# A change to a kernel

A Trainium2 kernel in raw Bass. Each change is traced through the code before it is run; then its result is given, and at the end why.

## The inputs

From the reference program:

~~~python
D_MODEL = 1024
BATCH = 1
SEQ = 1024
DEPTH = 2
DEC_BATCH = 8
DEC_SEQ = 4
PAST_LEN = 2048
PAGE_SIZE = 128
N_A_LAYERS = DEPTH // 2
N_B_LAYERS = DEPTH - N_A_LAYERS
SSM_GROUP = 16
SSM_GROUPS = D_MODEL // SSM_GROUP
SSM_STATE = 64
DT_MIN = 1e-3
DT_MAX = 1e-1
HEAD_DIM = 64
HEADS_PER_BRANCH = D_MODEL // HEAD_DIM
KV_HEADS_PER_BRANCH = 4
Q_PER_KV = HEADS_PER_BRANCH // KV_HEADS_PER_BRANCH
BRANCHES = ((128, 1), (512, 4), (2048, 16))
N_BRANCH = len(BRANCHES)
Q_WIDTH = N_BRANCH * HEADS_PER_BRANCH * HEAD_DIM
KV_WIDTH = N_BRANCH * 2 * KV_HEADS_PER_BRANCH * HEAD_DIM
ATTN_OUT = HEADS_PER_BRANCH * HEAD_DIM
D_FF = 4 * D_MODEL
ROPE_THETA = 10000.0
NORM_EPS = 1e-6
MAX_Q_BLOCK = 128
kernel_name = "yoco_s5_dilated_swa_decode_step"
~~~

The reference program's inputs, by name, type and shape:

~~~text
x_prompt: float32 [1, 1024, 1024]
x_sample: float32 [8, 4, 1024]
cache_kv_w128: float32 [8, 128, 2, 4, 64]
cache_kv_w512: float32 [8, 512, 2, 4, 64]
cache_kv_w2048: float32 [8, 2048, 2, 4, 64]
state_ssm_re: float32 [1, 8, 64, 64]
state_ssm_im: float32 [1, 8, 64, 64]
norm_mix: float32 [2, 1024]
norm_ffn: float32 [2, 1024]
ssm_a_re: float32 [1, 64, 64]
ssm_a_im: float32 [1, 64, 64]
ssm_log_dt: float32 [1, 64]
ssm_b_re: float32 [1, 64, 64, 16]
ssm_b_im: float32 [1, 64, 64, 16]
ssm_c_re: float32 [1, 64, 16, 64]
ssm_c_im: float32 [1, 64, 16, 64]
ssm_d: float32 [1, 1024]
w_glu: float32 [1, 1024, 2048]
kv_norm: float32 [1024]
w_kv: float32 [1024, 1536]
w_q: float32 [1, 1024, 3072]
w_o: float32 [1, 1024, 1024]
w_up: float32 [2, 1024, 4096]
w_down: float32 [2, 4096, 1024]
final_norm: float32 [1024]
~~~

## The kernel

This version passes the check below. Parts that the changes do not touch are left out, as marked.

~~~python
import concourse.bass as bass
from concourse import mybir
from contextlib import ExitStack
F32 = mybir.dt.float32
F32R = mybir.dt.float32r
ACT = mybir.ActivationFunctionType
ALU = mybir.AluOpType
AX = mybir.AxisListType
D = 1024
SEQ = 1024
NS, TS = 8, 4
NSMP = NS * TS
NT = SEQ + NSMP
KT = D // 128
TG, TW = 3, NT // 3
G, PST, GC = 64, 64, 16
# ... lines 17 to 23 left out
BR = ((128, 1), (512, 4), (2048, 16))
# ... lines 25 to 31 left out
XL_AT = XH_AT + KT * NT * 4
HIDH_AT = XL_AT + KT * NT * 4
# ... lines 34 to 38 left out
class Signals:
    def __init__(self, m, phase):
        self.m, self.phase = m, phase
    def __call__(self, name):
        sem = self.m.nc.alloc_semaphore(name=f"{self.phase}_{name}")
        self.m.used.append(sem)
        return sem
class Chain:
    def __init__(self, eng, sem, n=0):
        self.eng, self.sem, self.n = eng, sem, n
    def __call__(self, ins):
        self.n += 1
        ins.then_inc(self.sem, 1)
        self.eng.wait_ge(self.sem, self.n)
# ... lines 53 to 61 left out
        self.ps = ctx.enter_context(nc.psum_tensor("PS", [128, 8, 512], F32))
# ... lines 63 to 65 left out
        self.ident = self.at("IDENT", [128, 128], F32, SMALL_AT)
# ... lines 67 to 69 left out
        self.xh = self.at("XH", [128, KT, NT], F32R, XH_AT)
        self.xl = self.at("XL", [128, KT, NT], F32R, XL_AT)
# ... lines 72 to 74 left out
        self.wh = self.at("WH", [128, 2, 2048], F32R, WH_AT)
        self.wl = self.at("WL", [128, 2, 2048], F32R, WL_AT)
# ... lines 77 to 80 left out
    def at(self, name, shape, dt, offset):
        return self.nc.alloc_sbuf_tensor_at(name, shape, dt, offset=self.base + offset)
    def dram(self, name, shape):
        return self.nc.dram_tensor(name, shape, F32).ap()
class Ahead:
# ... lines 86 to 89 left out
    def load(self, sp, slot=None):
        for at, dst, src in self.loads:
            if slot is None or at == slot:
                sp.dma_start(dst, src).then_inc(self.w_in[at], 16)
    def hi(self, act, slot=None):
        for s in range(2) if slot is None else (slot,):
            act.wait_ge(self.w_in[s], self.per_slot)
            self.nc.scalar.activation(self.m.wh[:, s, :], self.m.raw[:, s, :], ACT.Copy).then_inc(self.w_hi, 1)
# ... lines 98 to 105 left out
class Norm:
    def __init__(self, nc, m, gain, at, frees=0, sums=0):
# ... lines 108 to 110 left out
        self.x_free, self.x_hi, self.x_lo, self.squared, self.gathered, self.parts, self.summed, self.mean, self.final = m.norm_signals
# ... lines 112 to 116 left out
    def hi(self, act, k):
        scale = 1.0 if self.gain is None else self.m.gain[:, self.gain, k:k + 1]
        self.nc.scalar.activation(self.m.xh[:, k, :], self.m.h[:, k, :], ACT.Copy, scale=scale).then_inc(self.x_hi, 1)
    def lo(self, dve, k):
        m = self.m
        dve.wait_ge(self.x_hi, self.at8 + k + 1)
        if self.gain is None:
            ins = self.nc.vector.tensor_tensor(m.xl[:, k, :], m.h[:, k, :], f32(m.xh[:, k, :]), ALU.subtract)
        else:
            ins = self.nc.vector.scalar_tensor_tensor(out=m.xl[:, k, :], in0=m.h[:, k, :], scalar=m.gain[:, self.gain, k:k + 1],
                                                      in1=f32(m.xh[:, k, :]), op0=ALU.mult, op1=ALU.subtract)
        ins.then_inc(self.x_lo, 1)
    def ready(self, pe, k):
        pe.wait_ge(self.x_lo, self.at8 + k + 1)
# ... lines 131 to 146 left out
    def sum_up(self, pe, outs):
        pe.wait_ge(self.parts, self.at2 + 2)
        for out, lo in outs:
            n = out.shape[1]
# ... lines 151 to 171 stand in the diff
    return ap.rearrange("p (t c) -> p t c", t=TG)
def mlp_ahead(nc, m, phase, w_up):
    up_v = w_up.rearrange("(k p) n -> p k n", p=128)
    return Ahead(nc, m, Signals(m, phase), [(j, m.raw[:, j, :].rearrange("p (k n) -> p k n", k=KT),
                                             up_v[:, :, 256 * j:256 * j + 256]) for j in range(2)])
def mlp_phase(nc, m, block, phase, ahead, norm, free, w_up, w_down, tail):
# ... lines 178 to 180 left out
    sig = Signals(m, phase)
    w_in, w_hi, w_lo, done = ahead.w_in, ahead.w_hi, ahead.w_lo, sig("done")
# ... lines 183 to 185 left out
    tail.done, tail.added, tail.w_lo, tail.inverse = done, added, w_lo, inverse
# ... lines 187 to 198 left out
    def _(sp):
        def body(c):
            for j in range(4):
                if is_last(c) and j >= 2:
                    continue
# ... lines 204 to 208 left out
    def _(act):
        def split_hi(c, j):
            act.wait_ge(w_in[j % 2], 16 * (2 * c + j // 2) + 16)
            nc.scalar.activation(m.wh[:, j % 2, :], m.raw[:, j % 2, :], ACT.Copy).then_inc(w_hi, 1)
        def body(c):
            for j in range(4):
                if j < 2:
                    for i in (2 * j, 2 * j + 1):
                        act.wait_ge(done, 12 * c + i + 1)
# ... lines 218 to 221 left out
                        nc.scalar.activation(m.hidh[:, i, :], m.tmp[:, 1, :], ACT.Copy).then_inc(hid_hi, 1)
# ... lines 223 to 226 left out
                act.wait_ge(done, 12 * c + USED[j])
# ... lines 228 to 230 left out
    def _(dve):
# ... lines 232 to 244 left out
        def body(c):
            first = isinstance(c, int) and c == 0
            for j in range(4):
# ... lines 248 to 259 left out
                else:
                    for i in range(4):
# ... lines 262 to 265 left out
                        dve.wait_ge(done, 12 * c + 4 + f + 1)
# ... lines 267 to 281 left out
    def _(pe):
        def body(c):
            first = isinstance(c, int) and c == 0
            for j in range(4):
                pe.wait_ge(w_lo, 4 * c + j + 1)
                wh, wl = m.wh[:, j % 2, :], m.wl[:, j % 2, :]
# ... lines 288 to 304 left out
                else:
                    for i in range(4):
# ... lines 307 to 326 left out
                        mm.then_inc(done, 1)
# ... lines 328 to 334 left out
    sig = Signals(m, phase)
# ... lines 336 to 338 left out
def mix_product_phase(nc, m, block, phase, w, gated, ahead, norm, w_next, before=None, ready=None):
    NB = KT if gated else KT // 2
    sig = Signals(m, phase)
    w_in, w_hi, w_lo = ahead.w_in, ahead.w_hi, ahead.w_lo
    done, added = sig("done"), sig("added")
# ... lines 344 to 346 left out
    x_ops = (m.xl, m.xh) if before else (m.xh, m.xl)
# ... lines 348 to 370 left out
    def _(act):
        def split_hi(b2, s):
            act.wait_ge(w_in[s], per_load * b2 + per_load)
            nc.scalar.activation(m.wh[:, s, :], m.raw[:, s, :], ACT.Copy).then_inc(w_hi, 1)
        def body(c):
            for s in range(2):
                if gated:
                    act.wait_ge(done, 4 * c + 2 * s + 1)
# ... lines 379 to 381 left out
                if last(c) and s:
                    for k in range(KT):
                        if k < KT - 1:
                            act.wait_ge(norm.x_free, norm.frees + k + 1)
                        else:
                            act.wait_ge(done, 2 * NB)
# ... lines 388 to 392 left out
                else:
                    act.wait_ge(done, 4 * c + 2 * s + 2)
# ... lines 395 to 400 left out
    def _(dve):
# ... lines 402 to 405 left out
        def add_gated(c, s):
            dve.wait_ge(gate, 2 * c + s + 1)
            dve.wait_ge(done, 4 * c + 2 * s + 2)
# ... lines 409 to 415 left out
        def add(c, s, i):
            dve.wait_ge(done, 4 * c + 2 * s + i + 1)
            hv = m.h[:, bass.ds(4 * c + 2 * s + i, 1), :].rearrange("p a (t n) -> p (a t) n", t=TG)
            nc.vector.tensor_tensor(hv, banks(m, i), hv, ALU.add).then_inc(added, 1)
        def body(c):
            for s in range(2):
                if not gated:
                    if before and isinstance(c, int) and c == 0 and s == 0:
                        dve.wait_ge(before.h_in, 32)
# ... lines 425 to 444 left out
    def _(pe):
        def body(c):
            first = isinstance(c, int) and c == 0
            for s in range(2):
                pe.wait_ge(w_lo, 2 * c + s + 1)
                wh, wl = m.wh[:, s, :], m.wl[:, s, :]
                for i in range(2):
                    if s or not first:
                        if not gated:
                            pe.wait_ge(added, 4 * c + 2 * s + i - 1)
                        elif i == 0:
                            pe.wait_ge(gate, 2 * c + s)
# ... lines 457 to 468 stand in the diff
EY_AT = XH_AT + 1024
W_AT = XL_AT + 1024
XS_AT = HIDH_AT
# ... lines 472 to 489 left out
        at = m.at
# ... lines 491 to 548 left out
class S5:
    def __init__(self, nc, m, s):
        sig = Signals(m, "s5")
# ... lines 552 to 568 left out
        self.scanned, self.st_t, self.st_kept, self.st_out, self.y_done, self.gelu, self.y_turned, self.x_hi, self.x_lo = (
            sig(n) for n in ("scanned", "st_t", "st_kept", "st_out", "y_done", "gelu", "y_turned", "x_hi", "x_lo"))
    def turn_y(self, pe, k):
        pe.wait_ge(self.gelu, 2 * k + 2)
        if k:
            pe.wait_ge(self.x_lo, k)
# ... lines 575 to 579 left out
def s5_phase(nc, m, block, s, f, a, outs, ahead):
    ps = m.ps
    S = lambda i: s.scr[:, i, :]
# ... lines 583 to 597 left out
    def _(sp):
        sp.dma_start(m.ident[:], a["c_ident"]).then_inc(f.ident_in, 16)
# ... lines 600 to 682 left out
    def _(act):
# ... lines 684 to 706 left out
        def keep_e(ch):
            act.wait_ge(f.et_turned, ch + 1)
            nc.scalar.activation(s.e[:, 4 * ch:4 * ch + 4].rearrange("p q i s -> p (q i s)"), bank4(6, 2), ACT.Copy).then_inc(f.e_kept, 1)
        def keep_u(b):
            act.wait_ge(f.u_turned, b + 1)
            nc.scalar.activation(s.u2v()[:, 4 * b:4 * b + 4, 0:NCH], ps[:, b % 4, :].rearrange("p (g j) -> p g j", j=NCH),
                                 ACT.Copy).then_inc(f.u_kept, 1)
        def keep_sample():
# ... lines 715 to 719 left out
            nc.scalar.activation(s.u2v()[0:64, G - 1, NCH + NS:UC], ps[0:64, 5, 0:NS], ACT.Copy).then_inc(f.us_kept, 1)
        def keep_increments(p):
# ... lines 722 to 725 left out
            nc.scalar.activation(s.sx[:, :, :, 2 * p:2 * p + 2].rearrange("p i n q -> p n i q"), v[:, NCH:NCH + NS],
                                 ACT.Copy).then_inc(f.inc_kept, 1)
# ... lines 728 to 733 left out
        nc.scalar.activation(S(9), S(7), ACT.Sin, scale=0.5).then_inc(f.act_v, 1)
# ... lines 735 to 740 left out
        for r, half in enumerate((slice(0, 64), slice(64, 128))):
            for i in range(2):
                src = ps[half, 2 + 2 * i:4 + 2 * i, :].rearrange("p b (q r c) -> p (b q) r c", r=2, c=GC)[:, :, r, :]
                nc.scalar.activation(s.cri[half, i], src, ACT.Copy, scale=-1.0 if i else 1.0).then_inc(f.c_kept, 1)
        act.wait_ge(f.h_t, 1)
        nc.scalar.activation(s.h0[:].rearrange("p i n q -> p (i n q)"), ps[:, 1, :], ACT.Copy)
        nc.scalar.activation(m.gain[:].rearrange("p a k -> p (a k)")[:, 0:48], ps[:, 7, 0:48], ACT.Copy).then_inc(f.c_kept, 1)
# ... lines 748 to 766 left out
        for b in range(4):
            act.wait_ge(f.k_done, b + 1)
            nc.scalar.activation(s.ksb[:, 2 * b:2 * b + 2].rearrange("p m n -> p (m n)"),
                                 ps[:, 4 + b % 2, 0:256], ACT.Copy).then_inc(f.k_kept, 1)
# ... lines 771 to 779 left out
        for u in range(UNITS):
            t, half = unit(u)
            if u == UNITS // 2:
                for k in OWN_KEPT:
                    act.wait_ge(f.own_done, k - OWN_KEPT[0] + 1)
                    for r in range(2):
                        nc.scalar.activation(y_view(k, r), ps[:, 2 * (k % 3) + r, :].rearrange("p (x t c) -> p x t c", x=4, c=GC),
                                             ACT.Copy).then_inc(f.own_kept, 1)
# ... lines 788 to 790 left out
            nc.scalar.activation(m.h[:, 4 * half:4 * half + 4, 128 * t:128 * t + n],
                                 ps[:, u % 4, :].rearrange("p (k c) -> p k c", k=4)[:, :, 0:n], ACT.Copy).then_inc(f.h_kept, 1)
# ... lines 793 to 798 left out
        nc.scalar.activation(s.gs[:].rearrange("p k (n t) -> p k t n", t=TS),
                             bank4(6, 2).rearrange("p (k t x) -> p k t x", k=KT, t=TS)[:, :, :, 0:NS], ACT.Copy).then_inc(f.ys_kept, 1)
        ahead.hi(act, 0)
        act.wait_ge(f.ys_kept, 1)
        for k in range(KT + 1):
# ... lines 804 to 814 left out
            if k:
                act.wait_ge(f.y_turned, k)
                nc.scalar.activation(m.xh[:, k - 1, SEQ:NT], s.gs[:, k - 1], ACT.Copy)
                nc.scalar.activation(m.xh[:, k - 1, 0:SEQ], bank4(6, 2), ACT.Copy).then_inc(f.x_hi, 1)
    @block.vector
    def _(dve):
# ... lines 821 to 835 left out
        nc.vector.tensor_tensor(s.dgmask[:], m.ident[0:32, 0:GC], m.ident[0:32, GC:2 * GC], ALU.add).then_inc(f.set0, 1)
# ... lines 837 to 922 left out
        for ch in range(4):
            qs = slice(8 * ch, 8 * ch + 8)
            v = lambda ap: ap[:].rearrange("p (q t c) -> p q t c", q=8, t=L)
            pv = [bc(s.pw[:, i, 1:9, qs].rearrange("p t q -> p q t"), 3, GC) for i in range(2)]
# ... lines 927 to 949 left out
        after, tt = s.states(1), s.xtmp
# ... lines 951 to 973 left out
        def low(k):
            dve.wait_ge(f.x_hi, k + 1)
            nc.vector.tensor_tensor(m.xl[:, k, SEQ:NT], s.gs[:, k], f32(m.xh[:, k, SEQ:NT]), ALU.subtract)
            nc.vector.tensor_tensor(m.xl[:, k, 0:SEQ], bank4(6, 2), f32(m.xh[:, k, 0:SEQ]), ALU.subtract).then_inc(f.x_lo, 1)
            if k == 3 or k == 6:
                ahead.lo(dve, k // 6)
# ... lines 980 to 1013 left out
    def _(pe):
# ... lines 1015 to 1019 left out
        tr(ps[0:32, 0, 96:128], s.dgr[:, 0, :], m.ident[0:NQ, 0:NQ]).then_inc(f.row_t, 1)
# ... lines 1021 to 1036 left out
        tr(ps[:, 7, 0:48], s.grows[:], m.ident[0:48, 0:48]).then_inc(f.h_t, 1)
# ... lines 1038 to 1195 left out
N_IT, LEAD = 12, 6
N_GR, N_STEPS = 12, 96
CHUNKS = ((0, 384), (384, 384), (768, NT - 768))
KIND = ("kv", "kv", "kv", "q0", "q0", "q0", "vt", "q1", "q1", "q1", "kt", "st")
class AttnMem:
    def __init__(self, m):
        at = m.at
# ... lines 1203 to 1212 left out
        self.v = at("V", [128, 3, NTT, HD], F32, HIDH_AT + 12288)
        self.qb1 = at("QB1", [128, NT], F32, HIDH_AT + 18432)
        self.mask = at("MASK", [128, 640], F32, HIDH_AT + 22656)
        self.cb = at("CB", [128, 2, SEQ], F32, HIDH_AT + 25216)
        self.raw = at("ARAW", [128, 2, KT, 128], F32, RAW_AT)
        self.wh = at("AWH", [128, 2, KT, 128], F32R, RAW_AT + 8192)
        self.wl = at("AWL", [128, 2, KT, 128], F32R, RAW_AT + 16384)
        self.rope = at("ROPE", [128, 2, NT], F32, RAW_AT + 24576)
        self.qa = at("QA", [128, 2, NT], F32, RAW_AT + 33024)
        self.qb0 = at("QB0", [128, NT], F32, RAW_AT + 41472)
        self.rsv = at("RSV", [128, NT], F32, RAW_AT + 45696)
        self.qs = at("QS", [128, 3, 8, NSMP], F32, TOP_AT + 768)
        self.kn = at("KN", [128, 2, 3, NSMP], F32, TOP_AT + 3840)
        self.vn = at("VN", [96, 256], F32, TOP_AT + 4608)
        self.at_s = at("AT_S", [128, KT, NSMP], F32, TOP_AT + 5632)
# ... lines 1228 to 1235 left out
        self.xd = m.dram("X_SCRATCH", (KT, 128, SEQ))
        self.hd = m.dram("H_SCRATCH", (128, KT, NT))
        self.kvr = ([at(f"KVR{i}", [128, 4, 512], F32, XH_AT + a) for i, a in enumerate((0, 8192, 16896, 25344))]
                    + [at(f"KVR{4 + i}", [128, 4, 512], F32, XL_AT + 8192 * i) for i in range(3)]
                    + [at("KVR7", [128, 4, 512], F32, HIDH_AT)]
                    + [at(f"KVR{8 + i}", [128, 4, 512], F32, RAW_AT + 8192 * i) for i in range(2)]
                    + [at(f"KVR{10 + i}", [128, 4, 512], F32, H_AT + 8192 * i) for i in range(3)])
        self.kt0 = at("KT0", [128, 2, 4, 2, 128], F32, RAW_AT + 40960)
        self.kt = [at("KT1", [128, 4, 2, 2, 128], F32, XL_AT + 24576), at("KT2", [128, 4, 2, 2, 128], F32, HIDH_AT + 8192)]
# ... lines 1245 to 1250 stand in the diff
        self.spt = at("SPT", [128, 2, 4, 128], F32, H_AT + 33344)
        self.cr = at("CR", [64, 512], F32R, SMALL_AT + 1536)
        self.cr_raw = at("CR_RAW", [64, 512], F32, TOP_AT + 6656)
# ... lines 1254 to 1257 left out
        self.xf = at("XF", [128, KT, NT], F32, XH_AT)
        self.obs = [self.ob[:, i] for i in range(2)] + [at(f"OB{2 + i}", [128, SEQ], F32, XH_AT + 8192 + 4096 * i)[:] for i in range(2)]
# ... lines 1260 to 1276 left out
def tile_rows(dram, b, t, first=0):
    names = " ".join("xyzw"[:len(dram.shape) - 1])
    v = dram.rearrange(f"(i r) {names} -> r i {names}", r=8)
    if b == 0:
        return [(v[:, 16 * t - first // 8:16 * t - first // 8 + 16], slice(0, 128))]
# ... lines 1282 to 1290 left out
def items_of(u):
    first = lambda x: min(N_GR * N_IT, N_IT + LEAD + (N_IT * x) // 8)
    return range(first(u), first(u + 1))
class ColTiles:
# ... lines 1295 to 1315 left out
    def hi(self, act, c):
        act.wait_ge(self.w_g, c + 1)
        self.nc.scalar.activation(self.s.wh[:, c % 2], self.s.raw[:, c % 2], ACT.Copy).then_inc(self.w_hi, 1)
# ... lines 1319 to 1353 left out
class Mixing:
# ... lines 1355 to 1357 left out
        sig = Signals(m, "mi")
# ... lines 1359 to 1361 left out
        self.ex, self.exd, self.step, self.made, self.turned, self.kept = (sig(n) for n in ("ex", "exd", "step", "made", "turned", "kept"))
# ... lines 1363 to 1372 left out
    def load_maxima(self, eng, g, sem):
# ... lines 1374 to 1377 left out
        for r in range(8):
            src = s.mld[g].rearrange("(r i) b t c -> r b t i c", r=8)[r, 0]
            eng.dma_start(s.ml3[:, 0, r].rearrange("p x h -> p (x h)"), src).then_inc(sem, 16)
            src = s.mld[g].rearrange("(e i) b (q h) c -> e b q h i c", e=2, h=2)[r // 4, 1, r % 4]
            eng.dma_start(s.ml3[:, 1, r].rearrange("p x h -> p (x h)"), src).then_inc(sem, 16)
    def pool_weights(self, pool, g):
        pool.wait_ge(self.kept, g + 1)
# ... lines 1385 to 1439 left out
    def act_keep(self, act, g, src):
        if g:
            act.wait_ge(self.ct_out, 16 * g)
        self.nc.scalar.activation(self.s.ct[:], src, ACT.Copy).then_inc(self.kept, 1)
# ... lines 1444 to 1467 left out
    def act_rows(self, act, g):
# ... lines 1469 to 1471 left out
        self.nc.scalar.activation(self.s.cr[:], self.s.cr_raw[:], ACT.Copy).then_inc(self.row_hi, 1)
    def dve_choice(self, dve):
        nc, s, ident = self.nc, self.s, self.m.ident
        for r in (slice(0, 32), slice(32, 64)):
            c = r.start
            nc.vector.tensor_tensor(s.sel1[r, :], ident[r, c:c + 12], ident[r, c + 12:c + 24], ALU.add).then_inc(self.sel_made, 1)
# ... lines 1478 to 1565 left out
class SampleKeys:
    def __init__(self, nc, m, s):
        sig = Signals(m, "sk")
        self.nc, self.m, self.s = nc, m, s
        self.kv0_in, self.kv_in = [sig("kv0_in0"), sig("kv0_in1")], [sig(f"kv_in{u}") for u in range(8)]
        self.turned, self.kept = sig("turned"), [sig("kept_act"), sig("kept_dve")]
# ... lines 1572 to 1575 left out
    def of(self, u):
        return [c for c, x in enumerate(self.groups) if x[0] == u]
    def by_dve(self, c):
        return int(self.groups[c][1] >= 5 and self.groups[c][2] == 1)
    def before(self, c):
        return sum(1 for i in range(c + 1) if self.by_dve(i) == self.by_dve(c))
    def tile(self, u, n, j, c, w):
        return self.s.kvr[KV_AT[u // 4][j]][:, n, c:c + w]
    def turn(self, pe, c):
        u, j, h = self.groups[c]
        ps = self.m.ps
# ... lines 1587 to 1590 left out
        if c >= 2:
            pe.wait_ge(self.kept[self.by_dve(c - 2)], self.before(c - 2))
# ... lines 1593 to 1597 left out
    def place(self, c):
        u, j, h = self.groups[c]
        dst = self.s.kt0[:, u // 4, 2 * h:2 * h + 2] if j == 0 else self.s.kt[u % 2][:, 2 * h:2 * h + 2, j // 5]
        return dst, self.m.ps[:, c % 2, :].rearrange("p (n x k) -> p n x k", n=2, x=2)
    def keep_act(self, act, c):
        act.wait_ge(self.turned, c + 1)
        dst, src = self.place(c)
        self.nc.scalar.activation(dst, src, ACT.Copy).then_inc(self.kept[0], 1)
    def keep_dve(self, dve, c):
        dve.wait_ge(self.turned, c + 1)
        dst, src = self.place(c)
        self.nc.vector.tensor_copy(dst, src).then_inc(self.kept[1], 1)
    def zero_queries(self, pool, b, zero):
        pool.dma_start(self.s.qbl[:, b], zero.to_broadcast([128, 2 * NSMP * 32])).then_inc(self.qb_zero, 16)
# ... lines 1612 to 1620 left out
def attention_phase(nc, m, block, s, a, outs, w, norm, mlp, mix, keys_s):
    ps = m.ps
# ... lines 1623 to 1633 left out
    sig = Signals(m, "at")
    root, rs_step, rope_made, turned_by = sig("root"), sig("rs_step"), sig("rope_made"), sig("turned_by")
    tables_in, spilled = sig("tables_in"), sig("spilled")
    prj, kept, swapped, v_moved, rotated, roped = (sig(n) for n in ("prj", "kept", "swapped", "v_moved", "rotated", "roped"))
    swapped = [swapped, sig("swapped1")]
    scores, maxed, ttr, expd, p_turned, p_kept0, p_kept1, pv, o_kept = (sig(n) for n in (
# ... lines 1640 to 1642 left out
    s.prj, s.roped, s.kept, s.scores, s.maxed, s.pv, s.o_kept, s.spilled = prj, roped, kept, scores, maxed, pv, o_kept, spilled
    s.o_stored = [(o_st[i], 16 * o_stores(N_STEPS, i)) for i in range(RO)]
    @block.sync
    def _(sp):
        for k in range(KT):
            if k == KT - 1:
                sp.wait_ge(mlp.done, FF // 512 * 12)
                sp.dma_start(s.rope[:], a["c_rope"].rearrange("x p n -> p x n")).then_inc(tables_in, 16)
                sp.dma_start(s.mask[:], a["c_mask"]).then_inc(tables_in, 16)
            sp.wait_ge(norm.final, k + 1)
            sp.dma_start(s.hd[:, k], m.h[:, k]).then_inc(spilled, 16)
        for c in range(36):
# ... lines 1655 to 1658 left out
            sp.wait_ge(kept, N_IT * n + (3, 6, 10)[kind])
# ... lines 1660 to 1672 left out
    def _(pool):
        def kv_out(n, kind):
# ... lines 1675 to 1677 left out
            first = SEQ - min(BR[b][0], SEQ)
            if kind == "vt":
                pool.wait_ge(kept, N_IT * n + 7)
# ... lines 1681 to 1683 left out
            elif kind == "kt":
                pool.wait_ge(kept, N_IT * n + 11)
# ... lines 1686 to 1688 left out
            else:
                pool.wait_ge(kept, N_IT * n + 12)
# ... lines 1691 to 1724 left out
    def _(act):
        def keep(i):
# ... lines 1727 to 1729 left out
            if kind == "vt":
                if n >= 3:
                    act.wait_ge(v_st, 16 * k_stores(n))
                    act.wait_ge(pv, 8 * (n - 2))
                nc.scalar.activation(s.v[:, n % 3].rearrange("p t e -> p (t e)"), ps[:, i % 3, :], ACT.Copy).then_inc(kept, 1)
            elif kind == "kt":
# ... lines 1736 to 1738 left out
                nc.scalar.activation(s.kout[:].rearrange("p t e -> p (t e)")[:, 0:w_], ps[:, i % 3, 0:w_], ACT.Copy).then_inc(kept, 1)
            elif kind == "st":
# ... lines 1741 to 1745 left out
                nc.scalar.activation(s.sout[:], ps[0:32, i % 3, 0:64], ACT.Copy).then_inc(kept, 1)
            else:
# ... lines 1748 to 1752 left out
                nc.scalar.activation(s.qa[:, c % 2, lo:lo + k], ps[:, i % 3, 0:k], ACT.Copy).then_inc(kept, 1)
# ... lines 1754 to 1758 left out
        def exps(u):
            g, b, t = group(u)
            k = 128 * keys(b, t)[1]
            act.wait_ge(maxed, u + 1)
# ... lines 1763 to 1767 left out
        def keep_p(u):
# ... lines 1769 to 1771 left out
            if u >= 2:
                act.wait_ge(pv, u - 1)
            nc.scalar.activation(s.pts[:, u % 2, 0:2, 0:k], ps[:, 5, :].rearrange("p (r n) -> p r n", r=2)[:, :, 0:k],
                                 ACT.Copy).then_inc(p_kept0, 1)
        def keep_o(u):
            act.wait_ge(pv, u + 1)
            if u >= RO:
                act.wait_ge(o_st[u % RO], 16 * o_stores(u, u % RO))
            nc.scalar.activation(s.ot[:, u % RO].rearrange("p j q -> p (j q)"), ps[:, 7, 0:256], ACT.Copy).then_inc(o_kept, 1)
# ... lines 1781 to 1806 left out
    def _(dve):
# ... lines 1808 to 1818 left out
        def turn_by(c, part):
# ... lines 1820 to 1825 left out
            else:
# ... lines 1827 to 1830 left out
                nc.vector.tensor_tensor(s.qs[:, b, 7], qa[:, SEQ:NT], qb[:, SEQ:NT], ALU.add).then_inc(roped, 1)
        def rotate(c):
# ... lines 1833 to 1836 left out
            if kind == 0:
                if n >= 1:
                    dve.wait_ge(prj, N_IT * n)
                dve.wait_ge(kept, N_IT * n + 3)
# ... lines 1841 to 1844 left out
                nc.vector.tensor_tensor(by_tile(qb[64:128, 0:SEQ], b, 1), by_tile(qa[64:128, 0:SEQ], b, 0),
                                        by_tile(s.rsv[64:128, 0:SEQ], b, 0), ALU.mult).then_inc(v_moved, 1)
# ... lines 1847 to 1856 left out
            if kind:
                nc.vector.tensor_tensor(by_tile(s.qt[:, n % 2, kind - 1], b, 1), xa, xb, ALU.add)
                nc.vector.tensor_tensor(s.qs[:, b, 2 * g + kind - 1], qa[:, SEQ:NT], qb[:, SEQ:NT], ALU.add).then_inc(roped, 1)
            else:
# ... lines 1861 to 1864 left out
                nc.vector.tensor_tensor(s.kn[k0:k0 + 64, g // 2, b], qa[rows, SEQ:NT], qb[rows, SEQ:NT], ALU.add).then_inc(roped, 1)
# ... lines 1866 to 1879 left out
        def maxima(u):
            g, b, t = group(u)
            k = 128 * keys(b, t)[1]
            mask = s.mask[:, 512:640] if b == 2 else s.mask[:, 256 * b + 256 - k:256 * b + 256]
# ... lines 1884 to 1891 left out
            nc.vector.tensor_scalar(s.ml[:, g, b, t, 0, :], s.mx[:, u % 2, :], -0.125, None, ALU.mult).then_inc(maxed, 1)
        def keep_p(u):
# ... lines 1894 to 1896 left out
            if u >= 2:
                dve.wait_ge(pv, u - 1)
# ... lines 1899 to 1924 left out
    def _(pe):
        def project(i):
            n, j, kind = i // N_IT, i % N_IT, KIND[i % N_IT]
            g, b = head_branch(n)
            if i >= 3:
                pe.wait_ge(kept, i - 2)
# ... lines 1931 to 1945 left out
            else:
# ... lines 1947 to 1951 left out
                for k in range(KT):
                    if i == 0:
                        norm.ready(pe, k)
                    wh, wl = s.wh[:, c % 2, k], s.wl[:, c % 2, k]
# ... lines 1956 to 1959 left out
        def score(u):
            g, b, t = group(u)
            n = u // 8
            k0, kn = keys(b, t)
            if t == 0:
                pe.wait_ge(roped, 3 * n + 3)
            if u:
                pe.wait_ge(maxed, u)
# ... lines 1968 to 1984 left out
        def values(u):
            g, b, t = group(u)
            n = u // 8
            k0, kn = keys(b, t)
# ... lines 1989 to 1992 left out
            for kb in range(kn):
                for x in range(2):
                    mm = nc.tensor.matmul(ps[64 * x:64 * x + 64, 7, 0:256].rearrange("p (j q) -> p j q", j=2),
                                          s.v[:, n % 3, k0 // 128 + kb, :], s.pts[:, u % 2, 2 * x:2 * x + 2, 128 * kb:128 * kb + 128],
                                          start=(kb == 0), stop=(kb == kn - 1))
            mm.then_inc(pv, 1)
        for i in range(N_IT + LEAD):
            project(i)
            if i == 1:
                norm.sum_up(pe, [(ps[:, 3 + x, 0:TW], TW * x) for x in range(TG)])
        score(0)
        for u in range(N_STEPS):
            if u + 1 < N_STEPS:
# ... lines 2006 to 2011 left out
            if u == 90:
                pe.wait_ge(kept, N_GR * N_IT)
            if u >= 90:
                keys_s.turn(pe, u - 90)
        values(N_STEPS - 1)
# ... lines 2017 to 2020 left out
def sample_phase(nc, m, block, s, a, mix, wo, keys_s):
    ps = m.ps
    sig = Signals(m, "sm")
    kv0_in, kv_in, sm_in = keys_s.kv0_in, keys_s.kv_in, [sig("sm_in0"), sig("sm_in1")]
# ... lines 2025 to 2030 stand in the diff
    tile, tiles = keys_s.tile, keys_s.tiles
    def result(k):
        return s.xf[:, k, 0:SEQ] if k < 4 else mix.acc(k)
# ... lines 2034 to 2036 left out
    def _(sp):
        def load(u, j):
            ns, t = slice(4 * (u // 4), 4 * (u // 4) + 4), u % 4
            dst = s.kvr[KV_AT[u // 4][j]]
            if j == 0:
                sp.dma_start(dst[:], a["cache_kv_w128"][ns].rearrange("n i x h e -> i n (x h e)")).then_inc(kv0_in[u // 4], 16)
                return
# ... lines 2044 to 2051 stand in the diff
            for j in tiles(u):
                if j != 4:
                    load(u, j)
            if u == 1:
                sp.wait_ge(s.roped, 3 * N_GR)
                mask(0)
                mask(1)
        load(4, 0)
        sp.wait_ge(s.scores, N_STEPS)
        load(3, 4)
        sp.wait_ge(s.pv, N_STEPS)
# ... lines 2063 to 2088 stand in the diff
        wo.load(sp, 1)
# ... lines 2090 to 2095 stand in the diff
        for sem, n in s.o_stored:
            pool.wait_ge(sem, n)
        mix.pool_rows(pool, 3, mix.rows, 1)
        for p in range(6, 12):
            mix.pool_piece(pool, p)
    @block.scalar
    def _(act):
        def exps(u):
# ... lines 2104 to 2111 stand in the diff
                for c in keys_s.of(u + 1):
                    if not keys_s.by_dve(c):
                        keys_s.keep_act(act, c)
            if u == 0:
                exps(0)
            act.wait_ge(p_turned, u + 1)
            if u >= 2:
                act.wait_ge(pv, u - 1)
            if u == 0:
                for sem, n in s.o_stored:
                    act.wait_ge(sem, n)
            nc.scalar.activation(s.spt[:, u % 2, 0:3, :], ps[:, 5, 0:384].rearrange("p (b n) -> p b n", b=3), ACT.Copy)
            nc.scalar.activation(s.spt[0:96, u % 2, 3, :], ps[0:96, 5, 384:512], ACT.Copy).then_inc(kept_p, 1)
# ... lines 2125 to 2136 left out
        act.wait_ge(pv, 7)
        for k in range(KT):
            if k < 4:
                act.wait_ge(x_in, 16 * 4)
            else:
# ... lines 2142 to 2159 stand in the diff
            for e in range(2):
                src = ps[64 * e:64 * e + 64, 6:8, :].rearrange("p b c -> p (b c)")[:, 256:528].rearrange("p (j c) -> p j c", j=2)
                src = src[:, :, 0:128].rearrange("p j (n h r) -> p r j n h", n=4, r=2)[:, :, :, :, 2 * e:2 * e + 2]
                for r in range(2):
                    dst = s.at_s[64 * r:64 * r + 64].rearrange("p (j e k) (n t) -> p e t j n k", j=2, e=2, t=TS)
                    ins = nc.vector.tensor_copy(dst[:, e, t, :, 4 * g:4 * g + 4, :], src[:, r])
            ins.then_inc(placed, 1)
        def low(k):
            dve.wait_ge(x_hi, k + 1)
            nc.vector.tensor_tensor(m.xh[:, k, 0:SEQ], result(k), f32(m.xl[:, k, 0:SEQ]), ALU.subtract).then_inc(x_lo, 1)
        def maxima(u):
            dve.wait_ge(sm_in[u % 2], 16 * (u // 2 + 1))
# ... lines 2172 to 2174 left out
            nc.vector.tensor_tensor_reduce(out=s.ss[:, u % 2, :], in0=ps[:, 3 + u % 2, 0:480], in1=s.smask[:, u % 2, :], scale=1.0,
                                           scalar=-3.0e38, op0=ALU.add, op1=ALU.max, accum_out=s.sst[:, 0, u:u + 1]).then_inc(masked, 1)
            dve.wait_ge(masked, u + 1)
# ... lines 2178 to 2182 left out
            nc.vector.tensor_scalar(s.spr[:, u % 2, :], s.spr[:, u % 2, :], s.sst[:, 3, u:u + 1], None, ALU.mult).then_inc(normed, 1)
        def piece(p):
            mix.dve_piece(dve, p, *((mix.x_out, 16 * (p // 3 + 3)) if p < 6 else (pv, 2)))
        mix.dve_choice(dve)
# ... lines 2187 to 2194 stand in the diff
                place(u - 1)
            if u + 1 < 8:
                if u:
                    dve.wait_ge(scores, u)
                for c in keys_s.of(u + 1):
                    if keys_s.by_dve(c):
                        keys_s.keep_dve(dve, c)
# ... lines 2202 to 2212 left out
                mix.dve_maxima(dve, 3)
            if u == 1:
                mix.dve_weights(dve, 3)
# ... lines 2216 to 2228 stand in the diff
        pe.wait_ge(s.kept, N_GR * N_IT)
        pe.wait_ge(s.maxed, N_STEPS)
        pe.wait_ge(s.o_kept, N_STEPS)
        def score(u):
            g, t = u // 4, u % 4
            for x in range(2):
                c = max(c for c in keys_s.of(u) if keys_s.by_dve(c) == x)
                pe.wait_ge(keys_s.kept[x], keys_s.before(c))
# ... lines 2237 to 2259 stand in the diff
            if u:
                pe.wait_ge(kept_p, u)
            for b in range(3):
# ... lines 2263 to 2269 stand in the diff
            for c in later[0:2]:
                keys_s.turn(pe, c)
            if u:
                choose(u - 1)
            for c in later[2:]:
                keys_s.turn(pe, c)
# ... lines 2276 to 2282 left out
                turn_p(0)
            for p in PIECES.get(u, ())[1:2]:
                mix.pe_spread(pe, p)
# ... lines 2286 to 2292 stand in the diff
            pe.wait_ge(kept_p, u + 1)
            nc.tensor.matmul(out, s.spt[0:96, u % 2, 3, :], s.vn[:], start=True, stop=False)
            for b, j in enumerate((0, 1 + t, 5 + t)):
                for n in range(4):
# ... lines 2297 to 2304 stand in the diff
        self.yf = m.at("YF", [128, KT, NT], F32, XH_AT)
        self.gained = Signals(m, "fin")("gained")
    def load(self, sp):
# ... lines 2308 to 2319 left out
def final_phase(nc, m, block, outs, tail):
    ps, norm, yf = m.ps, tail.norm, tail.yf
    sig = Signals(m, "fin")
# ... lines 2323 to 2327 left out
    def rows(t):
        return 128 if t < NTT else NSMP
    @block.tensor
    def _(pe):
        def columns(bank, src, vec):
            for t in range(NTT):
                nc.tensor.matmul(ps[:, bank, t:t + 1], src[:, 128 * t:128 * t + 128], vec, start=True, stop=True)
            nc.tensor.matmul(ps[:, bank, 8:9], src[:, NT - 128:NT], vec, start=True, stop=True)
            mm = nc.tensor.matmul(ps[0:NSMP, bank, 8:9], src[:, SEQ:NT], vec, start=True, stop=True)
# ... lines 2337 to 2354 left out
    def _(act):
# ... lines 2356 to 2360 left out
        for t in range(9):
            n = rows(t)
            act.wait_ge(turned, t + 1)
            nc.scalar.activation(yr[0:n, t, 0:512], ps[0:n, 2 * (t % 3), :], ACT.Copy, scale=fs[0:n, 5, t:t + 1]).then_inc(kept0, 1)
# ... lines 2365 to 2393 left out
def program(nc, a, outs):
    with ExitStack() as ctx:
        m = Mem(nc, ctx)
        s5, at = S5Mem(m), AttnMem(m)
# ... lines 2398 to 2402 left out
        with nc.Block() as block:
# ... lines 2404 to 2407 left out
            keys_s = SampleKeys(nc, m, at)
            w, mix = ColTiles(nc, m, at, Signals(m, "at"), a), Mixing(nc, m, at)
            tail0, tail1 = AttnTail(nc, m, w, n1), FinalTail(nc, m, n3)
            free = mix_product_phase(nc, m, block, "glu", a["w_glu"][0], True, glu, n0, up0)
            mlp_phase(nc, m, block, "mlp0", up0, n0, free, a["w_up"][0], a["w_down"][0], tail0)
# ... lines 2413 to 2419 stand in the diff
    + [(1, 1, G, PST)] * 2 + [(1, NS, G, PST)] * 2
def _constants(np):
    c = {"c_ident": np.eye(128, dtype=np.float32)}
    inv = (10000.0 ** (-np.arange(HD // 2, dtype=np.float64) / (HD // 2))).astype(np.float32)
    p = np.arange(128)
    col = np.arange(NT)
    pos = np.where(col < SEQ, 8 * (col % 128) + col // 128, 2048 + col % TS)
# ... lines 2427 to 2445 left out
    c["c_smask"] = sm
# ... lines 2447 to 2460 left out
~~~

## The check

Each version is built for the chip and then run in the instruction-level simulator with its race detector on. The run must end, and the outputs must be finite and agree with the reference within bounds. A version can fail by a data race, a semaphore race, a deadlock, NaN or inf, wrong values, a read of memory that it has not written, or a refusal by the build. The simulator fills memory that was never written with NaN and refuses most reads of bytes that still belong to an earlier tile.

## Change 1, to the kernel above

~~~diff
--- before.py
+++ after.py
@@ -151,21 +151,22 @@
             for part in range(2):
                 mm = self.nc.tensor.matmul(out, self.m.ones[:], self.sqr[:, part, lo:lo + n], start=(part == 0), stop=(part == 1))
         mm.then_inc(self.summed, 1)
-def product(nc, m, bank, wh, wl, xh, xl, kn, sem, ready=None, freed=None):
+def product(nc, m, bank, wh, wl, xh, xl, kn, sem, ready=None, freed=None, ts=range(TG)):
     for k in range(kn):
         if ready:
             ready(k)
-        for t in range(TG):
+        for t in ts:
             c = slice(t * TW, (t + 1) * TW)
             out = m.ps[:, bank + t, 0:TW]
             nc.tensor.matmul(out, wh(k), xh[:, k, c], start=(k == 0), stop=False)
             nc.tensor.matmul(out, wh(k), xl[:, k, c], start=False, stop=False)
-        for t in range(TG):
+        for t in ts:
             c = slice(t * TW, (t + 1) * TW)
             mm = nc.tensor.matmul(m.ps[:, bank + t, 0:TW], wl(k), xh[:, k, c], start=False, stop=(k == kn - 1))
         if freed is not None and k < kn - 1:
             mm.then_inc(freed, 1)
-    mm.then_inc(sem, 1)
+    if sem is not None:
+        mm.then_inc(sem, 1)
 def banks(m, s):
     return m.ps[:, 3 * s:3 * s + 3, 0:TW]
 def cols3(ap):
@@ -457,12 +458,24 @@
                         else:
                             pe.wait_ge(gated_out, 2 * c + s)
                     elif before:
+                        for sem, n in before.kept_groups:
+                            pe.wait_ge(sem, n)
+                    o = 128 * i
+                    if before and first and s == 0 and i == 0:
+                        cols = [lambda k, w=w: w[:, 256 * k:256 * k + 128] for w in (wh, wl)]
+                        def ready_first(k):
+                            if k == 4:
+                                before.choose_last(pe)
+                            ready(pe, k)
+                        product(nc, m, 0, *cols, *x_ops, KT, None, ready_first, ts=range(TG - 1))
+                        pe.wait_ge(before.s_lo, 1)
                         pe.wait_ge(before.masked, 8)
                         pe.wait_ge(before.kept_p, 8)
-                    o = 128 * i
+                        product(nc, m, 0, *cols, *x_ops, KT, done, ts=(TG - 1,))
+                        continue
                     product(nc, m, 3 * i, lambda k: wh[:, 256 * k + o:256 * k + o + 128],
                             lambda k: wl[:, 256 * k + o:256 * k + o + 128], *x_ops, KT, done,
-                            (lambda k: ready(pe, k)) if ready and first and s == 0 and i == 0 else None,
+                            (lambda k: ready(pe, k)) if ready and not before and first and s == 0 and i == 0 else None,
                             freed=norm.x_free if last(c) and s and i else None)
         loop(pe, body)
     return ((gate, NB), (gated_out, NB)) if gated else ((added, KT - 1), (added, KT))
@@ -1245,6 +1258,7 @@
         self.osb = at("OSB", [128, 2, 256], F32, HIDH_AT + 16384)
         self.smask = at("SMASK", [128, 2, 480], F32, HIDH_AT + 18432)
         self.qbl = at("QBL", [128, 3, 2, NSMP, 32], F32, RAW_AT + 16384)
+        self.snt = at("SNT", [96, NSMP * 16 + 16], F32, HIDH_AT + 22272)
         self.ss = at("SS", [128, 2, 480], F32, H_AT + 24576)
         self.spr = at("SPR", [128, 2, 480], F32, H_AT + 28416)
         self.sst = at("SST", [128, 4, 8], F32, H_AT + 32256)
@@ -2025,6 +2039,7 @@
     scores, masked, neg, expd, rec, normed = (sig(n) for n in ("scores", "masked", "neg", "expd", "rec", "normed"))
     p_turned, kept_p, pv, kept_o, picked, placed = (sig(n) for n in ("p_turned", "kept_p", "pv", "kept_o", "picked", "placed"))
     x_in, s_hi, x_hi, x_lo, s_lo = (sig(n) for n in ("x_in", "s_hi", "x_hi", "x_lo", "s_lo"))
+    new_zero, new_made, new_kept = (sig(n) for n in ("new_zero", "new_made", "new_kept"))
     s.s_lo = s_lo
     s.h_in, s.x_lo, s.masked, s.kept_p = sig("h_in"), x_lo, masked, kept_p
     mix.pv_sample = pv
@@ -2044,8 +2059,6 @@
             c, d = (a["cache_kv_w512"], BR[1][1]) if j < 5 else (a["cache_kv_w2048"], BR[2][1])
             sp.dma_start(dst[:], c[ns].rearrange("n (i d) x h e -> d i n (x h e)", d=d)[t]).then_inc(kv_in[u], 16)
         def mask(u):
-            if u >= 2:
-                sp.wait_ge(masked, u - 1)
             sp.dma_start(s.smask[:, u % 2], a["c_smask"][u // 4, u % 4]).then_inc(sm_in[u % 2], 16)
         sp.wait_ge(s.prj, N_GR * N_IT)
         for u in range(4):
@@ -2063,26 +2076,20 @@
         mix.load_maxima(sp, 3, mix.ml_late)
         for u, j in ((4, 1), (4, 5), (5, 2)):
             load(u, j)
-        mask(2)
-        mask(3)
         sp.wait_ge(pv, 2)
         load(7, 8)
-        mask(4)
         sp.wait_ge(pv, 3)
         load(5, 6)
         load(6, 3)
-        mask(5)
         sp.wait_ge(pv, 4)
         load(6, 7)
         load(7, 4)
-        mask(6)
         sp.wait_ge(s.spilled, 16 * KT)
         wo.load(sp, 0)
         sp.wait_ge(mix.x_out, 16 * 4)
         sp.wait_ge(mix.mixed, mix.adds(7))
         for k in range(4):
             sp.dma_start(s.xf[:, k, 0:SEQ], s.xd[k]).then_inc(x_in, 16)
-        mask(7)
         sp.wait_ge(pv, 7)
         sp.dma_start(m.h[:, 0:5], s.hd[:, 0:5]).then_inc(s.h_in, 16)
         sp.wait_ge(pv, 8)
@@ -2090,6 +2097,8 @@
         sp.dma_start(m.h[:, 5:8], s.hd[:, 5:8]).then_inc(s.h_in, 16)
     @block.gpsimd
     def _(pool):
+        pool.wait_ge(s.maxed, N_STEPS)
+        nc.gpsimd.memset(s.snt[:, 16 * NSMP:], 0.0).then_inc(new_zero, 1)
         for p in range(2, 6):
             mix.pool_piece(pool, p)
         mix.pool_weights(pool, 3)
@@ -2104,8 +2113,20 @@
             act.wait_ge(neg, u + 1)
             nc.scalar.activation(s.spr[:, u % 2, :], s.ss[:, u % 2, :], ACT.Exp, scale=0.125, bias=s.sst[:, 1, u:u + 1],
                                  accum_out=s.sst[:, 2, u:u + 1]).then_inc(expd, 1)
+            if u < 6:
+                act.wait_ge(masked, u + 1)
+                act.dma_start(s.smask[:, u % 2], a["c_smask"][(u + 2) // 4, (u + 2) % 4]).then_inc(sm_in[u % 2], 16)
+        def keep_o(u):
+            act.wait_ge(pv, u + 1)
+            if u >= 2:
+                act.wait_ge(picked, u - 1)
+            nc.scalar.activation(s.osb[:, u % 2, :], ps[:, 6 if u < 7 else 3, 0:256], ACT.Copy).then_inc(kept_o, 1)
+        act.wait_ge(new_made, 1)
+        nc.scalar.activation(s.snt[:, 0:16 * NSMP], ps[0:96, 4, :], ACT.Copy).then_inc(new_kept, 1)
         mix.act_rows(act, 2)
         for u in range(8):
+            if u:
+                keep_o(u - 1)
             if u + 1 < 8:
                 if u:
                     act.wait_ge(scores, u)
@@ -2142,18 +2163,14 @@
                 act.wait_ge(mix.mixed, 2 * (k - 3))
             nc.scalar.activation(m.xl[:, k, 0:SEQ], result(k), ACT.Copy).then_inc(x_hi, 1)
             if k == 2:
-                act.wait_ge(placed, 8)
-                nc.scalar.activation(m.xl[:, :, SEQ:NT], s.at_s[:], ACT.Copy).then_inc(s_hi, 1)
+                keep_o(7)
+        act.wait_ge(placed, 8)
+        nc.scalar.activation(m.xl[:, :, SEQ:NT], s.at_s[:], ACT.Copy).then_inc(s_hi, 1)
         wo.hi(act, 1)
     @block.vector
     def _(dve):
         dve.wait_ge(s.scores, N_STEPS)
         dve.wait_ge(s.pv, N_STEPS)
-        def keep_o(u):
-            dve.wait_ge(pv, u + 1)
-            if u >= 2:
-                dve.wait_ge(picked, u - 1)
-            nc.vector.tensor_copy(s.osb[:, u % 2, :], ps[:, 6 if u < 7 else 0, 0:256]).then_inc(kept_o, 1)
         def place(u):
             g, t = u // 4, u % 4
             dve.wait_ge(picked, u + 1)
@@ -2187,8 +2204,6 @@
         mix.dve_rows(dve, 2)
         maxima(0)
         for u in range(8):
-            if u:
-                keep_o(u - 1)
             if 0 < u < 7:
                 norm_p(u)
             if u:
@@ -2216,13 +2231,14 @@
             if u == 3:
                 mix.dve_rows(dve, 3)
         wo.lo(dve, 0)
-        keep_o(7)
-        low(0)
-        place(7)
+        for k in range(KT):
+            if k == 4:
+                dve.wait_ge(pv, 8)
+            low(k)
+            if k == 4:
+                place(7)
         dve.wait_ge(s_hi, 1)
         nc.vector.tensor_tensor(m.xh[:, :, SEQ:NT], s.at_s[:], f32(m.xl[:, :, SEQ:NT]), ALU.subtract).then_inc(s_lo, 1)
-        for k in range(1, KT):
-            low(k)
         wo.lo(dve, 1)
     @block.tensor
     def _(pe):
@@ -2237,23 +2253,32 @@
             if u >= 2:
                 pe.wait_ge(masked, u - 1)
             tok = 8 * t + 4 * g
+            if u == 0:
+                pe.wait_ge(s.maxed, N_STEPS)
             for b, j in enumerate((0, 1 + t, 5 + t)):
                 for x in range(2):
                     for n in range(4):
                         nc.tensor.matmul(ps[32 * n:32 * n + 32, 3 + u % 2, 128 * b:128 * b + 128], s.qbl[:, b, x, tok + n, :],
                                          kt(u, n, j, x), start=(x == 0), stop=(x == 1))
-            for b in range(3):
-                for x in range(2):
-                    mm = nc.tensor.matmul(ps[:, 3 + u % 2, 384 + 32 * b:416 + 32 * b],
-                                          s.qbl[:, b, x, tok:tok + 4, :].rearrange("p n h -> p (n h)"),
-                                          s.kn[:, x, b, :], start=(x == 0), stop=(x == 1))
+            if u == 0:
+                pe.wait_ge(new_kept, 1)
+            for n in range(4):
+                mm = nc.tensor.matmul(ps[32 * n:32 * n + 32, 3 + u % 2, 384:480], s.snt[:, 16 * (tok + n):16 * (tok + n) + 32],
+                                      m.ident[0:96, 0:96], start=True, stop=True)
             mm.then_inc(scores, 1)
+        def new_scores():
+            for x in range(2):
+                for b in range(3):
+                    mm = nc.tensor.matmul(ps[32 * b:32 * b + 32, 4, :].rearrange("p (n h) -> p n h", h=16), s.kn[:, x, b, :],
+                                          s.qbl[:, b, x, :, 0:16], start=(x == 0), stop=(x == 1))
+            mm.then_inc(new_made, 1)
         def choose(u):
             pe.wait_ge(kept_o, u + 1)
             for j in range(2):
                 mm = nc.tensor.transpose(ps[:, 6, 256 + 128 * j:384 + 128 * j], s.osb[:, u % 2, 128 * j:128 * j + 128], m.ident[:])
             mm.then_inc(picked, 1)
         pe.wait_ge(keys_s.qb_ready, 8)
+        new_scores()
         score(0)
         def turn_p(u):
             pe.wait_ge(normed, u + 1)
@@ -2263,7 +2288,7 @@
                 nc.tensor.transpose(ps[:, 5, 128 * b:128 * b + 128], s.spr[:, u % 2, 128 * b:128 * b + 128], m.ident[:])
             nc.tensor.transpose(ps[0:96, 5, 384:512], s.spr[:, u % 2, 384:480], m.ident[:]).then_inc(p_turned, 1)
         for u in range(8):
-            g, t, out = u // 4, u % 4, ps[:, 6 if u < 7 else 0, 0:256]
+            g, t, out = u // 4, u % 4, ps[:, 6 if u < 7 else 3, 0:256]
             later = keys_s.of(u + 1) if u < 7 else []
             if u == 7:
                 turn_p(7)
@@ -2286,7 +2311,7 @@
             if 0 < u < 7:
                 pe.wait_ge(placed, u)
             elif u == 7:
-                pe.wait_ge(keys_s.kept[0], keys_s.before(max(c for c in keys_s.of(7) if not keys_s.by_dve(c))))
+                pe.wait_ge(masked, 7)
             if u == 2:
                 mix.pe_turn(pe, 3, ps[0:96, 6, 384:512]).then_inc(mix.turned, 1)
                 pe.wait_ge(mix.kept, 4)
@@ -2297,8 +2322,14 @@
                     mm = nc.tensor.matmul(out[32 * n:32 * n + 32], s.spt[:, u % 2, b, 32 * n:32 * n + 32],
                                           tile(u, n, j, 256, 256), start=False, stop=(b == 2))
             mm.then_inc(pv, 1)
+    def choose_last(pe):
         pe.wait_ge(placed, 7)
-        choose(7)
+        pe.wait_ge(kept_o, 8)
+        for j in range(2):
+            mm = nc.tensor.transpose(ps[:, 6, 256 + 128 * j:384 + 128 * j], s.osb[:, 1, 128 * j:128 * j + 128], m.ident[:])
+        mm.then_inc(picked, 1)
+    s.choose_last, s.kept_groups = choose_last, [(keys_s.kept[x], keys_s.before(max(c for c in keys_s.of(7) if keys_s.by_dve(c) == x)))
+                                                 for x in range(2)]
 class FinalTail:
     def __init__(self, nc, m, norm):
         self.nc, self.m, self.norm = nc, m, norm
@@ -2413,7 +2444,7 @@
             attention_phase(nc, m, block, at, a, outs, w, n1, tail0, mix, keys_s)
             sample_phase(nc, m, block, at, a, mix, wo, keys_s)
             free = mix_product_phase(nc, m, block, "wo", a["w_o"][0], False, wo, n2, up1, at,
-                                     lambda pe, k: (pe.wait_ge(at.s_lo, 1), pe.wait_ge(at.x_lo, k + 1)))
+                                     lambda pe, k: pe.wait_ge(at.x_lo, k + 1))
             mlp_phase(nc, m, block, "mlp1", up1, n2, free, a["w_up"][1], a["w_down"][1], tail1)
             final_phase(nc, m, block, outs, tail1)
 _SHAPES = [(1, SEQ, D), (NS, TS, D)] + [(1, min(w, SEQ), 2, NKV, HD) for w, _ in BR] + [(NS, TS, 2, NKV, HD)] * 3 \
~~~

### Trace

1. Hunks in order.
 - `product`: gains `ts` and an optional `sem`.
 - `wo` PE body: first product split into t=0,1 (banks 0,1), then t=2 (bank 2), with `choose_last` at k=4.
 - `AttnMem`: new `SNT` at HIDH+22272.
 - Signals `new_zero`, `new_made`, `new_kept`.
 - SP: masks 2..7 dropped. Pool: waits `s.maxed`, memsets SNT's tail.
 - ACT: reloads masks, takes over `keep_o`, copies bank 4 into SNT; `s_hi` moves after the k loop.
 - DVE: loses `keep_o`; `low(0..7)` precede s_lo.
 - PE: `new_scores`, identity matmuls in `score`, unit 7's output in bank 3, `choose(7)` becomes `choose_last`.
 - `program`: `ready` waits x_lo only.

2. SNT bytes. 16*32+16 = 528 floats = 2112 B, so HIDH+22272 to 24384. SMASK is 3840 B from 18432 and ends exactly at 22272. QB1 is 4224 B from 18432, ending at 22656; MASK covers 22656 to 25216. Both old tiles overlap SNT. MASK's last reader is DVE `maxima(95)`, which increments `maxed` to 96. Pool waits `s.maxed` 96 before writing 24320..24384. ACT writes 22272..24320 after `new_made`, which follows PE's waits for maxed 96 and, in attention's `score(88)`, roped 36. Old readers are closed.

3. New-score layout. `new_scores` writes ps[32b:32b+32, 4, :] from kn [128,32] and qbl[..., 0:16], 32*16 = 512 columns, one full bank. The order is x outer, b inner; each start clears only its own quadrant b, so x=1 adds to x=0 correctly. SNT row 32b+key, column 16*token+head, then multiplies the 96x96 identity. Output row 32n+h, column 384+32b+key gets the score of token tok+n, as before.

4. Does the 32-column slice spoil rows 16..31? They now hold the next token's heads instead of head columns 16..31. `place` uses c=136 per j, n stride 32, and h in 2e..2e+1 with r in 0..1: columns 0..7 for j=0 and 8..15 for j=1. Only heads 0..15 are consumed. The other rows need only be finite, which other tokens' scores are. Closed.

5. Who writes every SNT column read? score(0) reads columns 0..79; the largest start is t=3, g=1, n=3: token 31, columns 496..527. Columns 512..527 come from Pool's memset. ACT's 0..511 are awaited by `pe.wait_ge(new_kept, 1)`. Nobody printed waits on `new_zero`. Is the memset ordered before score(7)? It is the first Pool instruction, ahead of pieces 2..5 and `pool_weights(pool, 3)`. Those feed the mixing: row weights for group 3 go out through Pool, come back to `act_rows`, and PE's later `pe_spread` uses them. PE also waits on DVE's `masked` and `placed`. This indirect chain plausibly reaches PE before score(7), but the Mixing bodies that would prove it are left out. In time the memset is many units early, so NaN is not expected. A detector complaint stays possible.

6. Bank 4. PE's `values(95)` had to consume turned probabilities, so the attention readers of the score banks are finished. score(1) next writes bank 4 after PE passed new_kept in score(0). No collision on printed lines.

7. Start-up cycle? ACT waits new_made first. PE reaches it after kept, maxed, o_kept and qb_ready 8; the printed ACT work before that point belongs to the attention phase, and PE waited for qb_ready before score(0) already. Pool's new wait on maxed 96 holds pieces 2 to 5, whose DVE counterparts run in the sample phase. No cycle.

8. Mask reload. SP sends masks 0 and 1. ACT at u=0..5 waits masked u+1 and sends mask u+2 to slot u%2. `maxima(2)` waits sm_in[0] >= 32, `maxima(7)` waits sm_in[1] >= 64; each slot gets 4 loads. The previous load of a slot had landed before masked u+1, so no two loads share a semaphore in flight. The tile is rewritten only after its reader. Closed.

9. `keep_o` on ACT. u=1: wait pv 1, copy bank 6 to osb slot 0. PE then does `choose(0)` on kept_o 1, DVE `place(0)` on picked 1, and values(1) waits placed 1. Middle, u=4: keep_o(3) waits pv 4 and picked 2; both precede. Key turns of unit u+1 beyond the first two need ACT's keep after keep_o, whose pv PE has already issued. Bank 6 has one accessor at a time. Unit 7: output in bank 3, last read by maxima(6), and PE waits masked 7. keep_o(7) waits pv 8, picked 6, copies bank 3 to slot 1.

10. The tail. ACT does x_hi 1..3, then keep_o(7). PE starts `wo` after kept_groups (banks 0,1 readers) and x_lo 1, which follows every earlier DVE instruction. It does k=0..3 with x_lo 1..4, then choose_last: placed 7 and kept_o 8 are available. DVE waits pv 8, does low(4), then place(7) on picked 8. ACT then does s_hi on placed 8, DVE low(5..7) and s_lo. No cycle.

11. Does low(0..3) before pv 8 overwrite live keys? It rewrites xh[:, 0..3, 0:1024], the same bytes SP had already loaded as xf. ACT's k=3..7 formerly waited placed 8; keep_o(7)'s pv 8 now covers the XL overwrite. DVE's explicit pv 8 covers xh k>=4.

12. Split product. TW=352; t=0,1 read columns 0..703, below 1024, so the late sample columns 1024..1055 are not touched. t=2 waits s_lo, masked 8, kept_p 8. Bank 3 for i=1 follows choose_last's kept_o 8. `done` rises once per i; the first half passes None. Transposes into bank 6 between open groups in banks 0,1 clear only bank 6's bits.

13. Legality: memset on SBUF by Pool is allowed; ACT reads PSUM and issues HWDGE DMA; K=96 matmuls start at partition 0; an output of 512 columns fits a bank.

14. Forecast: values, waits and banks agree. The riskiest access is the SNT tail memset without a direct waiter, held by the Pool-to-mixing-to-PE chain begun by its place ahead of `pool_piece`. A pass is likelier, with a data race as the main alternative.

Verdict before the run: it passes the check (chance of passing: 69 in 100).

### Result

The version failed with a data race.

~~~text
RaceCondition: Single-core race (core 0)
READ(SNT_160) without proper synchronization with prior op WRITE(SNT_160) which is Pool instruction #420, but this READ is only synchronized with Pool instructions through #57.
Prior Instruction I-15222 :  PL Memset wait:S[at_maxed]>=96 out=[dt.float32@SNT_160_set+512:[[528, 96], [1, 16]]] mode=Const constant=0  update:S[sm_new_zero]++1
Current Instruction I-16370 :  PE Matmult out=[dt.float32@PS_set+395648:[[4096, 32], [1, 96]]] in=[dt.float32@IDENT_52_set:[[128, 96], [1, 96]], dt.float32@SNT_160_set+496:[[528, 96], [1, 32]]] start_tensor_calc=True stop_tensor_calc=True tile_size=(128, 32) tile_position=(0, 96)  update:S[sm_scores]++1
~~~

## Trying a fix

Step 5 found it. `PL Memset` I-14222's counterpart in the message, I-15222 (Pool #420), writes `SNT` columns 512 to 527; PE I-16370 in `score(7)` reads 496 to 527, synchronized with Pool only through #57. That read needs a wait on `new_zero`.

~~~diff
--- before.py
+++ after.py
@@ -2263,4 +2263,6 @@
             if u == 0:
                 pe.wait_ge(new_kept, 1)
+            if u == 7:
+                pe.wait_ge(new_zero, 1)
             for n in range(4):
                 mm = nc.tensor.matmul(ps[32 * n:32 * n + 32, 3 + u % 2, 384:480], s.snt[:, 16 * (tok + n):16 * (tok + n) + 32],
~~~

Only token 31's slice crosses column 512, so a wait in `score(7)` covers every read of the memset's bytes. The memset raises `new_zero` once and itself needs only `maxed` 96 and the earlier Pool work, which likely needs nothing from `score(7)`. A cycle is therefore unlikely. The larger risk is a second race that the first report hid, in the moved `keep_o`, the mask reloads or the split product; their printed waits look complete. Chance of passing: 82 in 100.

The patched version passed the check.

The pass bears out that a wait on `new_zero` was the missing order. The patch cures the fault, though it was not run on a chip, and keeps every part of the change. It adds one wait, in `score(7)` alone. The try names "I-14222", but no such instruction is in the message: the memset is I-15222. Its forecast about earlier Pool work guessed at left-out lines.

## Why change 1 failed

The deciding rule is that a cross-engine read needs a wait that reaches the producer. It comes from the message, and the Trainium skill's architecture page likewise says that engines run in parallel and synchronize only through semaphores. Before the change PE took these scores straight from `s.kn` and `s.qbl`, so there was no `SNT` tail to read.

Harm on a chip is unclear. The tail feeds only query rows that `place` never picks; whether stale non-finite bytes, if any were there, could spread is not shown.

The trace in hindsight. Step 5 went wrong, though it found the place. It saw that "Nobody printed waits on `new_zero`", then let a supposed chain stand in for the wait: "This indirect chain plausibly reaches PE before score(7)". The printed lines show pieces of that chain, but none carries Pool's progress past the memset to PE, and the run showed that it did not.

The remark "In time the memset is many units early" was beside the point, since likely timing is not an order. The printed lines were enough to expect a race: the memset increments only `new_zero`, no printed line waits on it, and PE waits directly for just one of SNT's two writers, through `new_kept`.

Step 14 then weighed an unproved chain as holding the access and forecast a pass.

The column arithmetic in steps 2 and 5 recounts correctly. The first run ended at this race and so said nothing of the tail reordering in steps 10 to 12; the patched version keeps that reordering and passes the check.

To carry over. When a change adds a buffer filled by two engines, list each writer's completion semaphore and find a wait that reaches each writer, directly or through a chain of waits, before the read that spans both parts. A writer whose completion semaphore is never awaited should count as racing with that read unless printed lines prove another order.
